# A change to a kernel

A Trainium2 kernel in Tile. Each change is traced through the code before it is run; then its result is given, and at the end why.

## The reference

~~~python
import jax, jax.numpy as jnp
from jax import lax
import numpy as np
D_MODEL = 1024
BATCH = 1
SEQ = 2048
DEPTH = 1
CHUNK = 64
HEAD_DIM = 64
N_HEADS_A = 8
N_HEADS_B = 8
D_A = N_HEADS_A * HEAD_DIM
D_B = N_HEADS_B * HEAD_DIM
D_MIX = D_A + D_B
N_LEFT_CHUNKS = 8
BAND_CHUNKS = N_LEFT_CHUNKS + 1
REL_CLIP = 128
Q_BLOCK = 128
D_FF = 2816
CONV_WIDTH = 3
LN_EPS = 1e-5
DEEPNORM_ALPHA = (2.0 * DEPTH) ** 0.25
DEEPNORM_BETA = (8.0 * DEPTH) ** -0.25
PROJ_COLS = 3 * D_A + N_HEADS_A + 3 * D_B
SPLITS = (D_A, 2 * D_A, 3 * D_A, 3 * D_A + N_HEADS_A,
          3 * D_A + N_HEADS_A + D_B, 3 * D_A + N_HEADS_A + 2 * D_B)
kernel_name = "hymba_style_fox_chunkband_convffn_deepnorm"
def layer_norm(x, g, b):
    xf = x.astype(jnp.float32)
    mu = jnp.mean(xf, axis=-1, keepdims=True)
    var = jnp.mean(jnp.square(xf - mu), axis=-1, keepdims=True)
    y = (xf - mu) * lax.rsqrt(var + LN_EPS)
    return (y * g.astype(jnp.float32) + b.astype(jnp.float32)).astype(x.dtype)
def split_heads(t, n_heads):
    b, s, _ = t.shape
    return t.reshape(b, s, n_heads, HEAD_DIM).transpose(0, 2, 1, 3)
def forgetting_attention(q, k, v, log_f):
    b, h, s, d = q.shape
    n_blk = s // Q_BLOCK
    cum = jnp.cumsum(log_f.astype(jnp.float32), axis=-1)
    q_blocks = q.reshape(b, h, n_blk, Q_BLOCK, d).transpose(2, 0, 1, 3, 4)
    c_blocks = cum.reshape(b, h, n_blk, Q_BLOCK).transpose(2, 0, 1, 3)
    starts = jnp.arange(n_blk, dtype=jnp.int32) * Q_BLOCK
    k_pos = jnp.arange(s, dtype=jnp.int32)
    scale = d ** -0.5
    def one_block(args):
        qb, cb, start = args
        logits = jnp.einsum('bhqd,bhkd->bhqk', qb, k).astype(jnp.float32) * scale
        logits = logits + cb[..., :, None] - cum[..., None, :]
        q_pos = start + jnp.arange(Q_BLOCK, dtype=jnp.int32)
        causal = k_pos[None, :] <= q_pos[:, None]
        logits = jnp.where(causal, logits, -jnp.inf)
        p = jax.nn.softmax(logits, axis=-1)
        return jnp.einsum('bhqk,bhkd->bhqd', p.astype(v.dtype), v)
    out = lax.map(one_block, (q_blocks, c_blocks, starts))
    return out.transpose(1, 2, 0, 3, 4).reshape(b, h, s, d)
def chunked_band_attention(q, k, v, rel_bias):
    b, h, s, d = q.shape
    n_c = s // CHUNK
    band = BAND_CHUNKS * CHUNK
    qc = q.reshape(b, h, n_c, CHUNK, d)
    pad = ((0, 0), (0, 0), (N_LEFT_CHUNKS, 0), (0, 0), (0, 0))
    kp = jnp.pad(k.reshape(b, h, n_c, CHUNK, d), pad)
    vp = jnp.pad(v.reshape(b, h, n_c, CHUNK, d), pad)
    band_idx = np.arange(n_c)[:, None] + np.arange(BAND_CHUNKS)[None, :]
    k_band = kp[:, :, band_idx].reshape(b, h, n_c, band, d)
    v_band = vp[:, :, band_idx].reshape(b, h, n_c, band, d)
    dist = (N_LEFT_CHUNKS * CHUNK + np.arange(CHUNK)[:, None]) - np.arange(band)[None, :]
    rel_idx = np.clip(dist, -REL_CLIP, REL_CLIP) + REL_CLIP
    bias = rel_bias.astype(jnp.float32)[:, rel_idx]
    valid = (np.arange(n_c)[:, None] + np.arange(band)[None, :] // CHUNK) >= N_LEFT_CHUNKS
    logits = jnp.einsum('bhcqd,bhckd->bhcqk', qc, k_band).astype(jnp.float32) * (d ** -0.5)
    logits = logits + bias[None, :, None, :, :]
    logits = jnp.where(valid[None, None, :, None, :], logits, -jnp.inf)
    p = jax.nn.softmax(logits, axis=-1)
    out = jnp.einsum('bhcqk,bhckd->bhcqd', p.astype(v.dtype), v_band)
    return out.reshape(b, h, s, d)
def token_mixer(x, w_in, b_forget, rel_bias, w_out):
    b, s, _ = x.shape
    proj = x @ w_in
    q_a, k_a, v_a, f_a, q_b, k_b, v_b = jnp.split(proj, SPLITS, axis=-1)
    log_f = jax.nn.log_sigmoid((f_a + b_forget).astype(jnp.float32)).transpose(0, 2, 1)
    y_a = forgetting_attention(split_heads(q_a, N_HEADS_A), split_heads(k_a, N_HEADS_A),
                               split_heads(v_a, N_HEADS_A), log_f)
    y_b = chunked_band_attention(split_heads(q_b, N_HEADS_B), split_heads(k_b, N_HEADS_B),
                                 split_heads(v_b, N_HEADS_B), rel_bias)
    y = jnp.concatenate([y_a, y_b], axis=1)
    y = y.transpose(0, 2, 1, 3).reshape(b, s, D_MIX)
    return y @ w_out
def conv_ffn(x, w_up, conv_w, conv_b, w_down):
    s = x.shape[1]
    u = x @ w_up
    u_pad = jnp.pad(u, ((0, 0), (CONV_WIDTH - 1, 0), (0, 0)))
    u = sum(u_pad[:, j:j + s, :] * conv_w[j] for j in range(CONV_WIDTH)) + conv_b
    value, gate = jnp.split(u, 2, axis=-1)
    return (value * jax.nn.gelu(gate)) @ w_down
def setup_inputs(seed: int = 0) -> dict:
    key = jax.random.key(seed)
    ks = jax.random.split(key, 16)
    f32 = jnp.float32
    x = jax.random.normal(ks[0], (BATCH, SEQ, D_MODEL), f32)
    col_scale = np.ones((PROJ_COLS,), np.float32)
    col_scale[2 * D_A:3 * D_A] = DEEPNORM_BETA
    col_scale[SPLITS[5]:] = DEEPNORM_BETA
    w_in = jax.random.normal(ks[1], (DEPTH, D_MODEL, PROJ_COLS), f32) * (D_MODEL ** -0.5) * jnp.asarray(col_scale)
    b_forget = jax.random.uniform(ks[2], (DEPTH, N_HEADS_A), f32, 2.0, 5.0)
    rel_bias = jax.random.normal(ks[3], (DEPTH, N_HEADS_B, 2 * REL_CLIP + 1), f32) * 0.5
    w_out = jax.random.normal(ks[4], (DEPTH, D_MIX, D_MODEL), f32) * (D_MIX ** -0.5) * DEEPNORM_BETA
    ln1_g = 1.0 + 0.05 * jax.random.normal(ks[5], (DEPTH, D_MODEL), f32)
    ln1_b = 0.02 * jax.random.normal(ks[6], (DEPTH, D_MODEL), f32)
    w_up = jax.random.normal(ks[7], (DEPTH, D_MODEL, 2 * D_FF), f32) * (D_MODEL ** -0.5)
    conv_w = jax.random.normal(ks[8], (DEPTH, CONV_WIDTH, 2 * D_FF), f32) * (CONV_WIDTH ** -0.5)
    conv_b = 0.02 * jax.random.normal(ks[9], (DEPTH, 2 * D_FF), f32)
    w_down = jax.random.normal(ks[10], (DEPTH, D_FF, D_MODEL), f32) * (D_FF ** -0.5) * DEEPNORM_BETA
    ln2_g = 1.0 + 0.05 * jax.random.normal(ks[11], (DEPTH, D_MODEL), f32)
    ln2_b = 0.02 * jax.random.normal(ks[12], (DEPTH, D_MODEL), f32)
    return {"x": x, "w_in": w_in, "b_forget": b_forget, "rel_bias": rel_bias, "w_out": w_out,
            "ln1_g": ln1_g, "ln1_b": ln1_b, "w_up": w_up, "conv_w": conv_w, "conv_b": conv_b,
            "w_down": w_down, "ln2_g": ln2_g, "ln2_b": ln2_b}
def reference(x, w_in, b_forget, rel_bias, w_out, ln1_g, ln1_b, w_up, conv_w, conv_b,
              w_down, ln2_g, ln2_b):
    for l in range(DEPTH):
        mix = token_mixer(x, w_in[l], b_forget[l], rel_bias[l], w_out[l])
        x = layer_norm(DEEPNORM_ALPHA * x + mix, ln1_g[l], ln1_b[l])
        ffn = conv_ffn(x, w_up[l], conv_w[l], conv_b[l], w_down[l])
        x = layer_norm(DEEPNORM_ALPHA * x + ffn, ln2_g[l], ln2_b[l])
    return x
_drawn_inputs = setup_inputs
def setup_inputs(seed=0):
    import zlib
    import numpy as np
    out = dict(_drawn_inputs(seed))
    spreads = {}
    factors = {'rel_bias': 7.119, 'conv_b': 6.395, 'ln2_b': 2.892}
    for name, (base, spread) in spreads.items():
        noise = np.random.default_rng([zlib.crc32(name.encode()), seed]).standard_normal(out[name].shape)
        drawn = base * np.exp(spread * noise) if base else spread * noise
        out[name] = __import__('jax').numpy.asarray(drawn.astype(out[name].dtype))
    for name, factor in factors.items():
        out[name] = (out[name] * factor).astype(out[name].dtype)
    return out
~~~

## The kernel

This version passes the check below. Parts that the changes do not touch are left out, as marked.

~~~python
import collections
import itertools
from contextlib import ExitStack
import concourse.bass as bass
import concourse.tile as tile
from concourse import mybir
from concourse._compat import with_exitstack
from concourse.masks import make_identity
F32 = mybir.dt.float32
F32R = mybir.dt.float32r
BF16 = mybir.dt.bfloat16
AF = mybir.ActivationFunctionType
ALU = mybir.AluOpType
AX = mybir.AxisListType
PSUM = bass.MemoryType.PSUM
DRAM = bass.MemoryType.DRAM
P = 128
S = 2048
D = 1024
KT = D // P
HD = 64
NP = 8
CH = 512
HS = S // 2
NCH = S // CH
TQ = CH // P
D_FF = 2816
NF = D_FF // P
BAND = 640
MROW = 96
ALPHA = 2.0 ** 0.25
EPS = 1e-5
SCALE = HD ** -0.5
NEG = -1e30
LOWEST = -3e38
PT = 3
RATE1, RATE2 = 1.2, 0.78
KV, NKB, NSUM = 5, 7, 4
DLY_E = 8
VAT = (1, 1)
WFREE = 8
LAG_P = 3
HP = 1
LAG_S = 4
LAG_R = 14
UNIT = 1.0
UNITB = 1.0
DACC, YB = 3, 1
SLOTS_A, SLOTS_B = 56, 44
HELD = 8
UP_ORDER = (1, 6, 7, 5, 2, 3, 4)
UP_SUMS = {6: ((1, 0),), 7: ((2, 1),), 5: ((1, 1), (3, 2)), 2: ((0, 0),), 3: ((1, 1),), 4: ((2, 2),)}
ADD, SUB = ALU.add, ALU.subtract
DOWN = {
    1: ((0, 0), (1, 1), ADD, (0, 0), (1, 1), ADD, ((1, 1, ADD), (0, 0, ADD))),
    2: ((1, 0), (1, 1), ADD, (0, 0), None, None, ((1, 0, ADD), (1, 1, SUB))),
    3: ((0, 0), None, None, (0, 1), (1, 1), SUB, ((0, 1, ADD), (1, 1, ADD))),
    4: ((1, 1), None, None, (1, 0), (0, 0), SUB, ((0, 0, ADD), (1, 0, ADD))),
    5: ((0, 0), (0, 1), ADD, (1, 1), None, None, ((0, 0, SUB), (0, 1, ADD))),
    6: ((1, 0), (0, 0), SUB, (0, 0), (0, 1), ADD, ((1, 1, ADD),)),
    7: ((0, 1), (1, 1), SUB, (1, 0), (1, 1), ADD, ((0, 0, ADD),)),
}
DOWN_ORDER = (
    ((3,), ((0, 1), (1, 1)), ((0, 1), (1, 1)), ()),
    ((6,), ((0, 0),), ((0, 0), (0, 1)), ()),
    ((1,), ((1, 0),), ((0, 0), (1, 1)), ()),
    ((2, 4), (), ((0, 0), (1, 0)), ((1, 0),)),
    ((5,), (), ((1, 1),), ((0, 0),)),
    ((7,), (), ((1, 0), (1, 1)), ((0, 1), (1, 1))),
)
AHEAD_L, AHEAD_P, RESERVE = 5, 2, 16
DLY_V, DLY_R, DLY_Z = 24, 16, 16
TURN = 2
BIAS = 3
UPFIX = 0
GELUS = 2
YT, YK = 0.6, 0.44
FPOS = 2, 4, 6, 8
XPOS = 8, 5, 3, 1
def f32(ap):
    return ap.bitcast(F32)
@with_exitstack
def hymba_layer(
    ctx: ExitStack,
    tc: tile.TileContext,
    x: bass.AP,
    xT: bass.AP,
    w_qk: bass.AP,
    w_v: bass.AP,
    w_f: bass.AP,
    b_f: bass.AP,
    band: bass.AP,
    band_t: bass.AP,
    w_out: bass.AP,
    ln1: bass.AP,
    w_up: bass.AP,
    conv: bass.AP,
    w_down: bass.AP,
    ln2: bass.AP,
    out: bass.AP,
):
    nc = tc.nc
    def tl(pool, shape, dt, tag, bufs=None):
        return pool.tile(shape, dt, tag=tag, name=tag, bufs=bufs)
    consts = ctx.enter_context(tc.tile_pool(name="consts", bufs=1))
    dram = ctx.enter_context(tc.tile_pool(name="dram", bufs=1, space=DRAM))
    ident = tl(consts, [P, P], F32, "ident")
    make_identity(nc, ident)
    ident_b = tl(consts, [P, P], BF16, "ident_b")
    nc.vector.tensor_copy(ident_b, ident)
    ident_r = tl(consts, [P, P], F32R, "ident_r")
    nc.vector.tensor_copy(ident_r, ident)
    causal_b = tl(consts, [P, P], BF16, "causal_b")
    nc.gpsimd.memset(causal_b, 0.0)
    nc.gpsimd.affine_select(
        out=causal_b, in_=causal_b, compare_op=ALU.is_ge, fill=NEG,
        base=0, pattern=[[-1, P]], channel_multiplier=1,
    )
    causal_t = tl(consts, [P, 2 * P], BF16, "causal_t")
    nc.gpsimd.memset(causal_t, 0.0)
# ... lines 121 to 131 left out
    for s in range(2):
# ... lines 133 to 136 left out
        nc.vector.tensor_copy(r, o)
        ones_s.append(r)
    sel = tl(consts, [4, P], F32R, "sel")
    sel_f = tl(consts, [4, P], F32, "sel_f")
# ... lines 141 to 155 left out
    cum_d = tl(dram, [8, 2, S], F32, "cum_d")
    sum_d = tl(dram, [NP, NCH, 2, CH], F32, "sum_d")
    rec_d = tl(dram, [NP, NCH, 2, 2, CH], F32, "rec_d")
    y_d = tl(dram, [NP, P, S], F32, "y_d")
    x1_d = tl(dram, [S, D], F32, "x1_d")
    h_d = tl(dram, [NF, P, S], F32, "h_d")
    x1t_d = tl(dram, [NCH, KT, P, CH], F32, "x1t_d")
    halo = tl(consts, [P, 2, NF, 2], F32, "halo")
    cw = tl(consts, [P, 2, NF, 4], F32, "cw")
    nc.sync.dma_start(cw, conv)
    def split(hi, lo, src, hi_eng, lo_eng):
        if hi_eng is nc.scalar:
            nc.scalar.activation(hi, src, AF.Copy)
        else:
            hi_eng.tensor_copy(hi, src)
        lo_eng.tensor_tensor(lo, src, f32(hi), op=ALU.subtract)
    def mm3(acc, wh, wl, mh, ml, first, last):
        nc.tensor.matmul(acc, wh, mh, start=first, stop=False)
        nc.tensor.matmul(acc, wh, ml, start=False, stop=False)
        nc.tensor.matmul(acc, wl, mh, start=False, stop=last)
    class Slots:
        def __init__(self):
            self.now, self.free, self.held = 0, [], {}
        def add(self, pool, n):
            self.free += [(0, (pool, f"slot{i}")) for i in range(n)]
        def get(self, dt=F32):
            self.now += 1
            pool, tag = slot = self.free.pop(0)[1]
            tile = tl(pool, [P, CH], dt, tag)
            self.held[id(tile)] = slot, tile
            return tile
        def put(self, *tiles, delay=0):
            self.free += [(self.now + delay, self.held.pop(id(t))[0]) for t in tiles]
            self.free.sort(key=lambda x: x[0])
    class Banks:
        def __init__(self):
            self.pools, self.n = [], 0
        def add(self, pool, n):
            self.pools += [pool] * n
            self.n = 0
        def get(self):
            self.n += 1
            return tl(self.pools[(self.n - 1) % len(self.pools)], [P, CH], F32, "acc")
    class Choice:
        def __init__(self):
            self.dve = self.pool = 0.0
        def spend(self, dve):
            self.dve += dve
        def fixed(self, eng):
            if eng is nc.vector:
                self.dve += 0.6
            else:
                self.pool += 1.23
            return eng
        def engine(self):
            if self.dve + 0.6 <= self.pool + 1.23 + BIAS:
                self.dve += 0.6
                return nc.vector
            self.pool += 1.23
            return nc.gpsimd
        def tick(self, t):
            self.dve, self.pool = max(0.0, self.dve - t), max(0.0, self.pool - t)
    choice = Choice()
    def load_weights(src, mem):
        raws = [mem.get() for _ in range(2)]
        for n in range(2):
            half = f32(raws[n]).rearrange("p (k m) -> p k m", m=P)
            nc.sync.dma_start(half, src[:, KT // 2 * n : KT // 2 * (n + 1)])
        return raws
    def split_weights(raws, mem):
        ws = []
        for raw in raws:
            ws.append((mem.get(F32R), mem.get(F32R)))
            split(*ws[-1], f32(raw), nc.scalar, nc.gpsimd)
            mem.put(raw)
        return ws
    def weights(src, mem):
        return split_weights(load_weights(src, mem), mem)
    def part(ws, k):
        ks = slice(k % (KT // 2) * P, (k % (KT // 2) + 1) * P)
        return [w[:, ks] for w in ws[k // (KT // 2)]]
    def run_all(work):
        for _ in work:
            pass
    class Stream:
        def __init__(self, work):
            self.work, self.length = work, 0.0
        def step(self):
            t = next(self.work, None)
            self.length += t or 0.0
            return t is not None
    def weave(a, dense, rate):
        done, start = 0.0, dense.length
        for unit in a:
            done += unit
            while dense.length - start < done * rate and dense.step():
                pass
    def projection(mem, banks, state):
        xs = {}
        def load_tokens(c):
            for k in range(KT):
                raw = mem.get()
                nc.sync.dma_start(raw, xT[:, k, c * CH : (c + 1) * CH])
                xs[k, c] = mem.get(F32R), mem.get(F32R)
                split(*xs[k, c], raw, nc.scalar, nc.vector)
                mem.put(raw)
# ... lines 262 to 304 left out
        ahead = weights(w_qk[0, 0], mem)
# ... lines 306 to 365 left out
    def attention_pools(st):
        side = "right"
        def pool(name, bufs, space=bass.MemoryType.SB):
            return st.enter_context(tc.tile_pool(name=name, bufs=bufs, space=space, side=side))
        yp, pp, sm, qp = pool("a_y", 1), pool("a_p", 3), pool("a_sm", 4), pool("a_q", 2)
        kv, cst = pool("a_kv", KV), pool("a_cst", 1)
        ps = pool("a_ps", 2, PSUM), pool("a_pt", 2, PSUM), pool("a_py", YB, PSUM)
        KB = []
        for n in range(NKB):
            t = tl(cst, [P, CH], F32R, f"kb{n}")
            nc.gpsimd.memset(f32(t[HD:P]), 0.0)
            nc.gpsimd.memset(f32(t[MROW : MROW + 1]), 1.0)
            KB.append(t)
        QB = []
        for n in range(2):
            t = tl(cst, [P, CH], F32R, f"qb{n}")
            nc.vector.memset(f32(t[HD:P]), 0.0)
            nc.vector.memset(f32(t[HD : HD + 2]), 1.0)
            QB.append(t)
        return yp, pp, sm, qp, kv, *ps, KB, QB
    def attention(pools, chunks, ready):
        yp, pp, sm, qp, kv, ps_s, ps_t, ps_y, KB, QB = pools
        loads = 0
        steps = 0
# ... lines 390 to 420 left out
        def maxima(p, s, c, head, qs):
# ... lines 422 to 425 left out
            KR = HD + 2
# ... lines 427 to 470 left out
        def logits(p, s, c, head, qs, acc, n, j):
            fox = p < 4
            qa, qb = qs
            KM = MROW + 1
# ... lines 475 to 509 left out
        def join(s, y, yt):
            hs = slice(HD * s, HD * s + HD)
            sw = tl(yp, [P, CH], F32, "sw", 1)
            nc.scalar.activation(sw[hs], y[HD - HD * s : P - HD * s], AF.Copy)
            nc.vector.tensor_tensor(yt[hs], y[hs], sw[hs], op=ALU.add)
# ... lines 515 to 533 left out
        def scale(p, c, yt):
            rr = tl(yp, [4, CH], F32R, "row", 1)
            nc.sync.dma_start(f32(rr), rec_d[p, c].rearrange("s l t -> (s l) t"))
            rb = tl(ps_s, [P, CH], F32, "sc")
            nc.tensor.matmul(rb, sel, rr, start=True, stop=True)
            nc.vector.tensor_tensor(yt, rb, yt, op=ALU.mult)
            nc.sync.dma_start(y_d[p, :, c * CH : (c + 1) * CH], yt)
        work = [(p, s, c) for p in range(NP) for s in range(2) for c in chunks]
# ... lines 542 to 544 left out
        later = []
# ... lines 546 to 560 left out
        def run_later(until):
            while later and later[0][0] <= until:
                later.pop(0)[1]()
        def defer(lag, fn):
            later.append((now + lag, fn))
            later.sort(key=lambda x: x[0])
        def weigh(y, v, ph, pl, w, first, last):
            nc.tensor.matmul(y[:, w], v, ph, start=first, stop=False)
            nc.tensor.matmul(y[:, w], v, pl, start=False, stop=last)
        def close(p, s, c, y, acc):
            if s == 0:
                yts[p, c] = tl(yp, [P, CH], F32, "yt", 3)
                sums[p, c] = acc
            join(s, y, yts[p, c])
            if s == 1:
                defer(LAG_S, lambda: finish(p, c, (sums[p, c], acc)))
                defer(LAG_R, lambda: scale(p, c, yts[p, c]))
        hd, qs, ahead = start(0)
        run_all(ahead)
        for i, (p, s, c) in enumerate(work):
# ... lines 581 to 592 left out
            for n, j in enumerate(order):
                run_later(now)
                tile_of = logits(p, s, c, hd, qs, acc, n, j)
                last = n == len(order) - 1
                defer(LAG_P, lambda y=y, t=tile_of, n=n, last=last: weigh(y, *t, n == 0, last))
                if last:
                    defer(LAG_P, lambda p=p, s=s, c=c, y=y, acc=acc: close(p, s, c, y, acc))
                while done * len(order) < pieces * (n + 1):
                    next(ahead, None)
                    done += 1
                now += 1
                yield UNIT if p < 4 else UNITB
            run_all(ahead)
            hd, qs = nhd, nqs
        while later:
            now += 1
            run_later(now)
    class Step:
        def __init__(self, load, prepare, multiply, slots, time):
            self.load, self.prepare, self.multiply = load, prepare, multiply
            self.slots, self.time = slots, time
    def out_steps(c, mem, zp, banks, state, done):
        cs = slice(c * CH, (c + 1) * CH)
        ys, before = [], []
        def turn(m, z0):
            z, stt = state["z"], state["stt"]
            zt = f32(z0)
            tps = banks.get()
            for t in range(TQ):
                nc.tensor.transpose(tps[:, t * P : t * P + P], zt[:, t * P : t * P + P], ident)
            mem.put(z0)
            j, d = m // 4, m % 4 * P
            for t in range(TQ):
                nc.scalar.activation(f32(z[t][j])[:, d : d + P], tps[:, t * P : t * P + P], AF.Copy)
                if m % 4 == 3:
                    nc.vector.bn_stats(stt[:, t, j], f32(z[t][j]))
        def product_step(m):
            ws = []
            def load():
                if m == 0:
                    for k in range(KT):
                        ys.append(mem.get())
                        nc.sync.dma_start(ys[k], y_d[k, :, cs])
                ws.extend(load_weights(w_out[m], mem))
            def prepare():
                ws[:] = split_weights(ws, mem)
                if m == 0:
                    for k, raw in enumerate(ys):
                        ys[k] = mem.get(F32R), mem.get(F32R)
                        split(*ys[k], raw, nc.scalar, nc.vector)
                        mem.put(raw)
            def multiply():
                if m == 0:
                    state["z"] = [[mem.get() for _ in range(2)] for _ in range(TQ)]
                    state["stt"] = tl(zp, [P, TQ, 2, 6], F32, "bn", 2)
                acc = banks.get()
                for k in range(KT):
                    mm3(acc, *part(ws, k), *ys[k], k == 0, k == KT - 1)
                    yield 0.65
                    if before and k == TURN:
                        turn(*before.pop())
                        yield 0.4
                mem.put(*sum(ws, ()))
                z0 = mem.get()
                zt = f32(z0)
                nc.sync.dma_start(zt, xT[:, m, cs])
                nc.vector.scalar_tensor_tensor(zt, zt, ALPHA, acc, op0=ALU.mult, op1=ALU.add)
                before.append((m, z0))
                if m == KT - 1:
                    mem.put(*sum(ys, ()))
                    turn(*before.pop())
                    yield 0.4
                    done()
            return Step(load, prepare, multiply, 3 if m else 19, 5.4)
        return [product_step(m) for m in range(KT)]
    def scale_add(z, scale, bias, eng):
        if eng is nc.vector:
            nc.vector.scalar_tensor_tensor(z, z, scale, bias, op0=ALU.mult, op1=ALU.add)
        else:
            nc.scalar.activation(z, z, AF.Copy, scale=scale)
            eng.tensor_tensor(z, z, bias, op=ALU.add)
    def out_norm(c, mem, zp, banks, sink, gains, state):
        z = state["z"]
        mv = tl(zp, [P, TQ, 2], F32, "mv", 2)
        sd = tl(zp, [P, TQ], F32, "sd", 2)
        for t in range(TQ):
            nc.vector.bn_aggr(mv[:, t], state["stt"][:, t])
        nc.scalar.activation(sd, mv[:, :, 1], AF.Sqrt, bias=eps_t)
        nc.vector.reciprocal(sd, sd)
        for t in range(TQ):
            for j in range(2):
                zj = f32(z[t][j])
                nc.vector.scalar_tensor_tensor(zj, zj, mv[:, t, 0:1], f32(gains[j]), op0=ALU.subtract, op1=ALU.mult)
                scale_add(zj, sd[:, t : t + 1], f32(gains[2 + j]), nc.gpsimd if j else nc.vector)
                r0 = c * CH + t * P
                nc.sync.dma_start(x1_d[r0 : r0 + P, CH * j : CH * j + CH], zj)
            yield YT
        for k in range(KT):
            tps = banks.get()
            for t in range(TQ):
                zk = f32(z[t][k // 4])[:, k % 4 * P : k % 4 * P + P]
                nc.tensor.transpose(tps[:, t * P : t * P + P], zk, ident)
            z0 = mem.get()
            zt = f32(z0)
            nc.scalar.activation(zt, tps, AF.Copy)
            sink(k, zt)
            mem.put(z0)
            if k % 4 == 3:
                mem.put(*(z[t][k // 4] for t in range(TQ)))
            yield YK
    def convolve(v, src, s, f, before):
        w0, w1, w2, cb = (cw[:, s, f, n : n + 1] for n in range(4))
        nc.scalar.activation(v, src, AF.Identity, bias=cb, scale=w2)
        nc.vector.scalar_tensor_tensor(v[:, 1:], src[:, : CH - 1], w1, v[:, 1:], op0=ALU.mult, op1=ALU.add)
        nc.vector.scalar_tensor_tensor(v[:, 2:], src[:, : CH - 2], w0, v[:, 2:], op0=ALU.mult, op1=ALU.add)
        if before is not None:
            nc.vector.scalar_tensor_tensor(v[:, 0:2], before, w0, v[:, 0:2], op0=ALU.mult, op1=ALU.add)
            nc.vector.scalar_tensor_tensor(v[:, 0:1], before[:, 1:2], w1, v[:, 0:1], op0=ALU.mult, op1=ALU.add)
    def gate(f, c, value, g, mem):
        nc.scalar.activation(f32(g), f32(g), AF.Gelu_apprx_tanh)
        nc.vector.tensor_mul(f32(value), f32(value), f32(g))
        nc.sync.dma_start(h_d[f, :, c * CH : (c + 1) * CH], f32(value))
        mem.put(value, g, delay=DLY_V)
    class Pipeline:
        def __init__(self, mem, steps, chores):
            self.mem, self.steps, self.chores = mem, steps, chores
            self.loaded = self.prepared = 0
        def ahead(self, i):
            steps = self.steps
            while self.loaded < min(len(steps), i + AHEAD_L + 1):
                need = steps[self.loaded].slots
                if self.loaded > i + AHEAD_P and len(self.mem.free) < need + RESERVE:
                    break
                steps[self.loaded].load()
                self.loaded += 1
            while self.prepared < min(self.loaded, i + AHEAD_P + 1):
                steps[self.prepared].prepare()
                self.prepared += 1
        def run(self):
            for i, step in enumerate(self.steps):
                self.ahead(i)
                choice.tick(step.time)
                run_all(step.multiply() or ())
                if self.chores:
                    self.chores.popleft()()
            while self.chores:
                self.chores.popleft()()
    def nothing():
        pass
    def ffn_up2(ca, fs, mem, banks):
        HK = KT // 2
        xs = {}
        before, steps = [], []
        def subtract(o, x, y):
            choice.engine().tensor_tensor(f32(o), f32(x), f32(y), op=ALU.subtract)
        def tokens_step(k):
            b = {}
            def load():
                for n in UP_ORDER:
                    xs[n, k] = mem.get(F32R), mem.get(F32R)
                for i in range(2):
                    for q in range(2):
                        b[i, q] = mem.get()
                        nc.sync.dma_start(f32(b[i, q]), x1t_d[ca + q, HK * i + k])
            def prepare():
                t1, t2, t3, t4 = ts = [mem.get() for _ in range(4)]
                subtract(t1, b[0, 1], b[0, 0])
                subtract(t2, b[1, 1], t1)
                subtract(t3, b[1, 1], b[0, 1])
                subtract(t4, b[1, 0], t2)
                for n, src in zip((1, 6, 7, 5, 2, 3, 4), (b[0, 0], t2, t3, t1, b[1, 0], b[1, 1], t4)):
                    split(*xs[n, k], f32(src), nc.scalar, choice.engine())
                mem.put(*b.values(), *ts)
            return Step(load, prepare, nothing, 22, 0)
        def half(src):
            return src.rearrange("p (k m) -> p k m", m=P)
        def outputs(f, r):
            choice.spend(7.7)
            c = [[f32(r[2 * i + j]) for j in range(2)] for i in range(2)]
            for q in range(2):
                vs = []
                for s in range(2):
                    last = c[s][0][:, CH - 2 :] if q else halo[:, s, f] if ca else None
                    vs.append(mem.get())
                    convolve(f32(vs[s]), c[s][q], s, f, last)
                gate(f, ca + q, *vs, mem)
            if ca + 2 < NCH:
                for s in range(2):
                    nc.vector.tensor_copy(halo[:, s, f], c[s][1][:, CH - 2 :])
            mem.put(*r.values(), delay=DLY_R)
        def block_steps(f):
            a, s, r = {}, {}, {}
            def weight_sum(o, x, y, op):
                if o not in s:
                    s[o] = mem.get()
                choice.engine().tensor_tensor(f32(s[o]), f32(x), f32(y), op=op)
                return s[o]
            operand = {
                1: lambda: a[0, 0],
                6: lambda: weight_sum(2, weight_sum(1, a[1, 0], a[1, 1], ALU.add), a[0, 0], ALU.subtract),
                7: lambda: weight_sum(3, a[0, 0], a[1, 0], ALU.subtract),
                5: lambda: s[1],
                2: lambda: a[0, 1],
                3: lambda: weight_sum(2, a[0, 1], s[2], ALU.subtract),
                4: lambda: a[1, 1],
            }
            def last_used(n):
                used = {7: (a, (0, 0), a, (1, 0), s, 3), 5: (s, 1), 3: (a, (0, 1), s, 2), 4: (a, (1, 1))}.get(n, ())
                return [d[i] for d, i in zip(used[::2], used[1::2])]
            def product_step(n):
                ops = []
                def load():
                    if n == UP_ORDER[0]:
                        for i in range(2):
                            for j in range(2):
                                a[i, j] = mem.get()
                                nc.sync.dma_start(half(f32(a[i, j])), w_up[f, :, i, HK * j : HK * j + HK])
                def prepare():
                    src = operand[n]()
                    ops.extend((mem.get(F32R), mem.get(F32R)))
                    split(*ops, f32(src), nc.scalar, choice.fixed(nc.gpsimd) if UPFIX else choice.engine())
                    mem.put(*last_used(n))
                def multiply():
                    acc = banks.get()
                    for k in range(HK):
                        ks = slice(P * k, P * k + P)
                        mm3(acc, *(o[:, ks] for o in ops), *xs[n, k], k == 0, k == HK - 1)
                    mem.put(*ops)
                    if f == fs[-1]:
                        mem.put(*(o for k in range(HK) for o in xs[n, k]))
                    if n == 1:
                        r[0] = mem.get()
                        nc.scalar.activation(f32(r[0]), acc, AF.Copy)
                    for o, u in UP_SUMS.get(n, ()):
                        choice.spend(0.65)
                        if o not in r:
                            r[o] = mem.get()
                        nc.vector.tensor_tensor(f32(r[o]), acc, f32(r[u]), op=ALU.add)
                    if n == UP_ORDER[-1]:
                        outputs(f, r)
                return Step(load, prepare, multiply, 4, 2.6)
            return [product_step(n) for n in UP_ORDER]
        return [tokens_step(k) for k in range(HK)], [x for f in fs for x in block_steps(f)]
    def ffn_down2(ca, mem, zp, banks, gains, later, end):
        HF = NF // 2
        h, w, zs, accs = {}, {}, {}, {}
        done = set()
        stt = [tl(zp, [P, TQ, 2, 6], F32, "bn2", 4) for _ in range(2)]
        def residual(i, j):
            for t in range(TQ):
                z = zs[i, j, t] = mem.get()
                r0 = (ca + i) * CH + t * P
                nc.sync.dma_start(f32(z), x1_d[r0 : r0 + P, CH * j : CH * j + CH])
        def combine(u, v, op, eng):
            src, tmp = f32(u), []
            if v is not None:
                tmp = [mem.get()]
                src = f32(tmp[0])
                choice.engine().tensor_tensor(src, f32(u), f32(v), op=op)
            hi, lo = mem.get(F32R), mem.get(F32R)
            split(hi, lo, src, nc.scalar, choice.fixed(eng))
            mem.put(*tmp)
            return hi, lo
        def add(n, t):
            for i, j, op in DOWN[n][6]:
                z = f32(zs[i, j, t])
                scale = 1.0 if (i, j, t) in done else ALPHA
                done.add((i, j, t))
                choice.spend(0.66)
                nc.vector.scalar_tensor_tensor(z, z, scale, accs[n, t], op0=ALU.mult, op1=op)
        def finish(i, ts):
            mv = tl(zp, [P, TQ, 2], F32, "mv2", 2)
            sd = tl(zp, [P, TQ], F32, "sd2", 2)
            for t in ts:
                for j in range(2):
                    choice.spend(0.6)
                    nc.vector.bn_stats(stt[i][:, t, j], f32(zs[i, j, t]))
                nc.vector.bn_aggr(mv[:, t], stt[i][:, t])
                yield
            tt = slice(ts[0], ts[-1] + 1)
            nc.scalar.activation(sd[:, tt], mv[:, tt, 1], AF.Sqrt, bias=eps_t)
            nc.vector.reciprocal(sd[:, tt], sd[:, tt])
            for t in ts:
                for j in range(2):
                    z = f32(zs[i, j, t])
                    nc.vector.scalar_tensor_tensor(z, z, mv[:, t, 0:1], f32(gains[j]),
                                                   op0=ALU.subtract, op1=ALU.mult)
                    choice.spend(0.7)
                    eng = nc.vector if len(ts) == 1 else choice.engine()
                    scale_add(z, sd[:, t : t + 1], f32(gains[2 + j]), eng)
                    r0 = (ca + i) * CH + t * P
                    nc.sync.dma_start(out[r0 : r0 + P, CH * j : CH * j + CH], z)
                    mem.put(zs[i, j, t], delay=DLY_Z)
                yield
        held = []
        def product_step(g, k, n):
            ns, blocks, rows, used = DOWN_ORDER[g]
            (i0, j0), u2, aop, (k0, l0), v2, bop, _ = DOWN[n]
            ops = []
            def load():
                for i, j in ((i0, j0), u2) if u2 else ((i0, j0),):
                    if (i, j, k) not in h:
                        h[i, j, k] = mem.get()
                        cs = slice((ca + i) * CH, (ca + i + 1) * CH)
                        nc.sync.dma_start(f32(h[i, j, k]), h_d[HF * j + k, :, cs])
                if n == ns[0]:
                    for i, j in rows:
                        w[g, k, i, j] = mem.get()
                        r0 = (HF * i + k) * P
                        nc.sync.dma_start(f32(w[g, k, i, j]), w_down[r0 : r0 + P, CH * j : CH * j + CH])
            def prepare():
                ops.extend(combine(h[i0, j0, k], u2 and h[(*u2, k)], aop, nc.vector))
                ops.extend(combine(w[g, k, k0, l0], v2 and w[(g, k, *v2)], bop, nc.gpsimd))
                if n == ns[-1]:
                    mem.put(*(w.pop((g, k, *b)) for b in rows), *(h.pop((*b, k)) for b in used))
            def multiply():
                if k == 0:
                    for t in range(TQ):
                        accs[n, t] = banks.get()
                    if n == ns[0]:
                        for i, j in blocks:
                            residual(i, j)
                        if ns == (5,):
                            later(finish(1, range(TQ)), 2 * TQ + 1)
                hold = end and ns == (7,) and k >= HF - HELD
                if hold:
                    held.append(ops)
                for t in range(TQ):
                    sl = slice(t * P, t * P + P)
                    if not hold:
                        mm3(accs[n, t], *(o[:, sl] for o in ops[:2]), *ops[2:], k == 0, k == HF - 1)
                    elif k == HF - 1:
                        for o in held:
                            mm3(accs[n, t], o[0][:, sl], o[1][:, sl], *o[2:], False, o is ops)
                    if k == HF - 1:
                        add(n, t)
                        if hold:
                            run_all(finish(0, [t]))
                if not hold:
                    mem.put(*ops)
                if k == HF - 1 and ns == (7,) and not end:
                    later(finish(0, range(TQ)), 2 * TQ + 1)
            return Step(load, prepare, multiply, 4, 2.6)
        return [product_step(g, k, n) for g, o in enumerate(DOWN_ORDER) for k in range(HF) for n in o[0]]
    with ExitStack() as st:
        small = st.enter_context(tc.tile_pool(name="small", bufs=1))
        zp = small
        mem, banks = Slots(), Banks()
        mem.add(st.enter_context(tc.tile_pool(name="d_s", bufs=1)), SLOTS_A)
        banks.add(st.enter_context(tc.tile_pool(name="d_ps", bufs=DACC, space=PSUM)), DACC)
        bf_t = tl(small, [8, 1], F32, "bf_t")
        nc.sync.dma_start(bf_t, b_f)
        gains = []
        def to_dram(c):
            return lambda k, zt: nc.sync.dma_start(x1t_d[c, k], zt)
        state = {"groups": 0}
        def dense_work():
            yield from projection(mem, banks, state)
            for n in range(4):
                gains.append(mem.get())
                src = ln1[n // 2, n % 2 * CH : n % 2 * CH + CH]
                nc.sync.dma_start(gains[n], src.partition_broadcast(P))
            for c in range(2):
                part = {}
                for step in out_steps(c, mem, zp, banks, part, nothing):
                    step.load()
                    step.prepare()
                    yield from step.multiply()
                yield from out_norm(c, mem, zp, banks, to_dram(c), gains, part)
        dense = Stream(dense_work())
        def projected(groups):
            while state["groups"] < groups:
                dense.step()
        with ExitStack() as inner:
            projected(1)
            pools = attention_pools(inner)
            weave(attention(pools, [0, 1], lambda p: projected(p // 2 + 1)), dense, RATE1)
            weave(attention(pools, [2, 3], lambda p: projected(4 + p // 2 + 1)), dense, RATE2)
        while dense.step():
            pass
        side = dict(side="right")
        mem.add(st.enter_context(tc.tile_pool(name="r_s", bufs=1, **side)), SLOTS_B)
        banks.add(st.enter_context(tc.tile_pool(name="r_ps", bufs=8 - DACC, space=PSUM, **side)), 8 - DACC)
        chores = collections.deque()
        def later(work, n):
            chores.extend([lambda: next(work, None)] * n)
        def load_norms():
            for n in range(4):
                nc.sync.dma_start(f32(gains[n]), ln2[n // 2, n % 2 * CH : n % 2 * CH + CH].partition_broadcast(P))
        def normed(c, state):
            def done():
                later(out_norm(c, mem, zp, banks, to_dram(c), gains, state), KT + TQ + 1)
                if c == NCH - 1:
                    chores.append(load_norms)
            return done
        first, up01 = ffn_up2(0, range(NF), mem, banks)
        second, up23 = ffn_up2(2, range(NF), mem, banks)
        outs = []
        for c in range(2, NCH):
            state = {}
            outs.append(out_steps(c, mem, zp, banks, state, normed(c, state)))
        for n, i in enumerate(FPOS):
            outs[0].insert(i, first[n])
        down01 = ffn_down2(0, mem, zp, banks, gains, later, False)
        for n, i in zip(range(4), XPOS):
            down01.insert(len(down01) - i, second[n])
        down23 = ffn_down2(2, mem, zp, banks, gains, later, True)
        work = Pipeline(mem, outs[0] + up01 + outs[1] + down01 + up23 + down23, chores)
        work.run()
def _pack(inputs):
    import numpy as np
    g = {k: np.asarray(v) for k, v in inputs.items()}
    x = g["x"][0]
    w_in = g["w_in"][0]
    nA = 3 * 512 + 8
    cols = {
        0: (0, 512, 1024),
        1: (nA, nA + 512, nA + 1024),
    }
    def kt(w):
        return w.reshape(KT, P, w.shape[1]).transpose(1, 0, 2)
    w_qk = np.stack([
        np.stack([kt(w_in[:, cols[p // 4][j] + P * (p % 4) :][:, :P]) for j in range(2)])
        for p in range(NP)
    ])
    w_v = np.stack([kt(w_in[:, cols[i][2] + 256 * j :][:, :256]) for i in range(2) for j in range(2)])
    w_f = kt(w_in[:, 1536:1544])
    d = (BAND - P) + np.arange(P)[:, None] - np.arange(BAND)[None, :]
    band = g["rel_bias"][0][:, np.clip(d, -128, 128) + 128]
    d = np.arange(2 * P)[None, :] - np.arange(P)[:, None]
    band_t = g["rel_bias"][0][:, np.clip(d, -128, 128) + 128]
    w_up = g["w_up"][0].reshape(KT, P, 2, NF, P).transpose(3, 1, 2, 0, 4)
    conv = np.concatenate([g["conv_w"][0], g["conv_b"]], axis=0)
    conv = conv.reshape(4, 2, NF, P).transpose(3, 1, 2, 0)
    arrays = {
        "x": x,
        "xT": kt(x.T),
        "w_qk": w_qk,
        "w_v": w_v,
        "w_f": w_f,
        "b_f": g["b_forget"][0][:, None],
        "band": band,
        "band_t": band_t,
        "w_out": g["w_out"][0].reshape(KT, P, KT, P).transpose(2, 1, 0, 3),
        "ln1": np.concatenate([g["ln1_g"], g["ln1_b"]], axis=0),
        "w_up": w_up,
        "conv": conv,
        "w_down": g["w_down"][0],
        "ln2": np.concatenate([g["ln2_g"], g["ln2_b"]], axis=0),
    }
    return {k: np.ascontiguousarray(v) for k, v in arrays.items()}
def kernel(**inputs):
    import concourse.bacc as bacc
    from concourse.bass_utils import run_bass_kernel_spmd
    nc = bacc.Bacc("TRN2", target_bir_lowering=False, num_devices=1)
    arrays, args = {}, []
    for name, a in _pack(inputs).items():
        arrays[f"in_{name}_dram"] = a
        args.append(
            nc.dram_tensor(f"in_{name}_dram", a.shape, mybir.dt.from_np(a.dtype), kind="ExternalInput").ap()
        )
    args.append(nc.dram_tensor("out_dram", (S, D), F32, kind="ExternalOutput").ap())
    with tile.TileContext(nc) as tc:
        hymba_layer(tc, *args)
    r = run_bass_kernel_spmd(nc, [arrays], core_ids=[0])
    return r.results[0]["out_dram"].reshape(1, S, D)
~~~

## The check

Each version is built for the chip and then run in the instruction-level simulator with its race detector on. The run must end, and the outputs must be finite and agree with the reference within bounds. A version can fail by a data race, a semaphore race, a deadlock, NaN or inf, wrong values, a read of memory that it has not written, or a refusal by the build. The simulator fills memory that was never written with NaN and refuses most reads of bytes that still belong to an earlier tile. Tile gives a tile its slot at its first write; tiles of one tag take their slots in the order in which the code first writes them, while other ready work may be reordered; a deadlock over slots is found when the kernel is built. The race detector takes semaphore waits and drains, with what follows from them, as order. Queue order serves between TensorE's matmuls and transposes, except in the row-tile case below; on another engine it does not order a compute instruction's write after an earlier compute instruction's read, whatever the distance. It also counts as data races, when nothing orders them, two engines on one PSUM bank and 32-partition quadrant, reads included; two matmuls from different row tiles of one tiling mode into one bank and quadrant; and two Pool instructions in which different Q7 cores both read or both write the same 16 partitions, the cores being counted from each operand's start partition. A wait on an engine's compute instruction covers its earlier compute instructions. Most reads of SBUF or PSUM bytes last written under another tensor's name are refused, padding included.

## Change 1, to the kernel above

~~~diff
--- before.py
+++ after.py
@@ -46,7 +46,7 @@
 UNIT = 1.0
 UNITB = 1.0
 DACC, YB = 3, 1
-SLOTS_A, SLOTS_B = 56, 44
+SLOTS_A, SLOTS_B = 54, 46
 HELD = 8
 UP_ORDER = (1, 6, 7, 5, 2, 3, 4)
 UP_SUMS = {6: ((1, 0),), 7: ((2, 1),), 5: ((1, 1), (3, 2)), 2: ((0, 0),), 3: ((1, 1),), 4: ((2, 2),)}
@@ -75,7 +75,8 @@
 UPFIX = 0
 GELUS = 2
 YT, YK = 0.6, 0.44
-FPOS = 2, 4, 6, 8
+FPOS = 5, 6, 7, 8
+OLEAD = 8
 XPOS = 8, 5, 3, 1
 def f32(ap):
     return ap.bitcast(F32)
@@ -717,8 +718,8 @@
         def __init__(self, mem, steps, chores):
             self.mem, self.steps, self.chores = mem, steps, chores
             self.loaded = self.prepared = 0
-        def ahead(self, i):
-            steps = self.steps
+        def ahead(self, i, most=None):
+            steps = self.steps[:most]
             while self.loaded < min(len(steps), i + AHEAD_L + 1):
                 need = steps[self.loaded].slots
                 if self.loaded > i + AHEAD_P and len(self.mem.free) < need + RESERVE:
@@ -733,21 +734,22 @@
                 self.ahead(i)
                 choice.tick(step.time)
                 run_all(step.multiply() or ())
-                if self.chores:
-                    self.chores.popleft()()
+                for _ in range(2 if i < 7 else 1):
+                    if self.chores:
+                        self.chores.popleft()()
             while self.chores:
                 self.chores.popleft()()
     def nothing():
         pass
-    def ffn_up2(ca, fs, mem, banks):
+    def ffn_up2(ca, fs, mem, banks, before):
         HK = KT // 2
         xs = {}
-        before, steps = [], []
         def subtract(o, x, y):
             choice.engine().tensor_tensor(f32(o), f32(x), f32(y), op=ALU.subtract)
         def tokens_step(k):
             b = {}
             def load():
+                before(ca + 1, HK + k)
                 for n in UP_ORDER:
                     xs[n, k] = mem.get(F32R), mem.get(F32R)
                 for i in range(2):
@@ -944,35 +946,16 @@
         nc.sync.dma_start(bf_t, b_f)
         gains = []
         def to_dram(c):
-            return lambda k, zt: nc.sync.dma_start(x1t_d[c, k], zt)
+            def sink(k, zt):
+                nc.sync.dma_start(x1t_d[c, k], zt)
+                written.add((c, k))
+            return sink
+        written = set()
+        def before(c, k):
+            while (c, k) not in written:
+                chores.popleft()()
         state = {"groups": 0}
-        def dense_work():
-            yield from projection(mem, banks, state)
-            for n in range(4):
-                gains.append(mem.get())
-                src = ln1[n // 2, n % 2 * CH : n % 2 * CH + CH]
-                nc.sync.dma_start(gains[n], src.partition_broadcast(P))
-            for c in range(2):
-                part = {}
-                for step in out_steps(c, mem, zp, banks, part, nothing):
-                    step.load()
-                    step.prepare()
-                    yield from step.multiply()
-                yield from out_norm(c, mem, zp, banks, to_dram(c), gains, part)
-        dense = Stream(dense_work())
-        def projected(groups):
-            while state["groups"] < groups:
-                dense.step()
-        with ExitStack() as inner:
-            projected(1)
-            pools = attention_pools(inner)
-            weave(attention(pools, [0, 1], lambda p: projected(p // 2 + 1)), dense, RATE1)
-            weave(attention(pools, [2, 3], lambda p: projected(4 + p // 2 + 1)), dense, RATE2)
-        while dense.step():
-            pass
-        side = dict(side="right")
-        mem.add(st.enter_context(tc.tile_pool(name="r_s", bufs=1, **side)), SLOTS_B)
-        banks.add(st.enter_context(tc.tile_pool(name="r_ps", bufs=8 - DACC, space=PSUM, **side)), 8 - DACC)
+        beats = 0
         chores = collections.deque()
         def later(work, n):
             chores.extend([lambda: next(work, None)] * n)
@@ -985,19 +968,55 @@
                 if c == NCH - 1:
                     chores.append(load_norms)
             return done
-        first, up01 = ffn_up2(0, range(NF), mem, banks)
-        second, up23 = ffn_up2(2, range(NF), mem, banks)
+        def dense_work():
+            yield from projection(mem, banks, state)
+            for n in range(4):
+                gains.append(mem.get())
+                src = ln1[n // 2, n % 2 * CH : n % 2 * CH + CH]
+                nc.sync.dma_start(gains[n], src.partition_broadcast(P))
+            for c in range(2):
+                part = {}
+                for step in out_steps(c, mem, zp, banks, part, normed(c, part)):
+                    step.load()
+                    step.prepare()
+                    for t in step.multiply():
+                        yield t
+                        if chores and not beat(3):
+                            chores.popleft()()
+        def beat(n):
+            nonlocal beats
+            beats += 1
+            return beats % n
+        dense = Stream(dense_work())
+        def projected(groups):
+            while state["groups"] < groups:
+                dense.step()
+        with ExitStack() as inner:
+            projected(1)
+            pools = attention_pools(inner)
+            weave(attention(pools, [0, 1], lambda p: projected(p // 2 + 1)), dense, RATE1)
+            weave(attention(pools, [2, 3], lambda p: projected(4 + p // 2 + 1)), dense, RATE2)
+        side = dict(side="right")
+        mem.add(st.enter_context(tc.tile_pool(name="r_s", bufs=1, **side)), SLOTS_B)
+        banks.add(st.enter_context(tc.tile_pool(name="r_ps", bufs=8 - DACC, space=PSUM, **side)), 8 - DACC)
+        first, up01 = ffn_up2(0, range(NF), mem, banks, before)
+        second, up23 = ffn_up2(2, range(NF), mem, banks, before)
         outs = []
         for c in range(2, NCH):
             state = {}
             outs.append(out_steps(c, mem, zp, banks, state, normed(c, state)))
+        outs = outs[0] + outs[1]
+        lead = outs[:OLEAD]
         for n, i in enumerate(FPOS):
-            outs[0].insert(i, first[n])
+            lead.insert(n + i, first[n])
         down01 = ffn_down2(0, mem, zp, banks, gains, later, False)
         for n, i in zip(range(4), XPOS):
             down01.insert(len(down01) - i, second[n])
         down23 = ffn_down2(2, mem, zp, banks, gains, later, True)
-        work = Pipeline(mem, outs[0] + up01 + outs[1] + down01 + up23 + down23, chores)
+        work = Pipeline(mem, lead + up01 + outs[OLEAD:] + down01 + up23 + down23, chores)
+        work.ahead(0, 1)
+        while dense.step():
+            pass
         work.run()
 def _pack(inputs):
     import numpy as np
~~~

### Trace

1. Hunks, in order.
 - `SLOTS_A, SLOTS_B = 54, 46`: slot tags in `d_s` and `r_s`, 2 KiB per partition each.
 - `FPOS = 5, 6, 7, 8`, `OLEAD = 8`: positions of the token steps.
 - `ahead(self, i, most=None)`: slices the step list.
 - `run`: two chores per step while `i < 7`.
 - `ffn_up2(..., before)`: the dead lists go, and a call `before(ca + 1, HK + k)` precedes each token load.
 - `to_dram`: `sink` also records `(c, k)` in `written`.
 - `dense_work`: `out_norm` moves from an inline `yield from` into `chores`, popped every third yield.
 - The tail: `r_s` and `r_ps` are opened, and step 0 loaded and prepared, before the dense stream is drained. `lead` replaces `outs[0]`.

2. Space. 54 + 46 = 100 slots, as 56 + 44 was. In the attention phase the left side shrinks by 4 KiB. The right-hand pools open only after `inner` closes. PSUM is 3 + 2 + 2 + 1 = 8 banks, then 3 + 5 = 8. Neither grows.

3. Names. `outputs` calls `convolve`, whose `before` is its own parameter. `out_steps` has its own `before = []`. The list removed from `ffn_up2` had no printed reader. `written`, `chores`, `beats` and `normed` are bound before the stream first steps. `steps[:None]` is the whole list, and `nonlocal beats` finds the outer `beats = 0`.

4. Do the 54 slots suffice in `dense_work` now that chunk 0's norm overlaps chunk 1's products? At chunk 1, a middle m: gains 4, chunk 0 `z` 8, chunk 1 `z` 8, split `ys` 16, weights 4, pending `z0` 1, chore `z0` 1, making 42. The raw/split transition adds about one. That is below 54. The projection's slot use is partly left out (`projection`), so its own peak under 54 cannot be formed.

5. Small tiles. `bn` has 2 buffers. Chunk 1's first `bn_stats` comes at m = 3 while chunk 0's are held, so two are live. Chunk 2's first write comes in the pipeline at m = 3, after chunk 1's `bn_aggr` has been issued (step 6 counts this). `mv` and `sd` never have more than two live.

6. Are the `x1t_d` reads traced after their writes? `tokens_step(k)` reads chunks `ca`, `ca+1` at k and 4+k. The last written of those is `(ca+1, 4+k)`, since chores are first-in first-out. The list is m0..m4, T0, m5, T1, m6, T2, m7, T3. `self.ahead(0)` reaches index 5, and `before(1, 4)` pops chunk 1's four norm calls and five transposes, leaving 4 of 13 calls. `work.ahead(0, 1)` touches only index 0, so no token load precedes the drained stream. For `second`, chunk 3's calls finish early in `down01`, long before positions 8, 5, 3, 1 from its end. The DMA write and read are then in Tile's program order and get a completion wait. `x1_d` reads come later still.

7. `y_d` reads. Step 0 of `lead` reads chunk 2 after both weaves have run `while later:` to the end, so `scale` has issued those writes. Chunks 0 and 1 are written in the first weave. The stream reaches `out_steps` only after all projection groups; removing norm yields moves only chunk 1's steps, not chunk 0's. The second weave already follows the first.

8. Slot peak in the pipeline. At i = 9: gains 4, `ys` 16, `z` 8, `z0` 1, token splits 42, m7 weights 4 = 75. Loading T3 takes 18, making 93. Its preparation takes 4 temporaries, making 97, then returns 8, making 89. At i = 10 the first up step loads unconditionally: 4, making 93, and preparation takes 2, making 95; m7's later gets follow puts. The limit is 100, so `self.free.pop(0)` is not reached empty.

9. PSUM inside the dense multiply. One `acc` stays open while three chores and one `turn` may take a bank. `d_ps` has 3 slots; one is held and two are released and reused in turn, each `tps` being copied out before the next chore. Slots come from the free ones, so no cycle appears. `before` pops chores only between multiplies.

10. Bank rotation after `r_ps` is added. `banks.add` resets `n = 0` with positions 0..2 in `d_ps` and 3..7 in `r_ps`. In the old order the gets before `down01` were 16 + 154 + 8 + 16 = 194, position 2 mod 8. Product 3 then holds positions 2..5 for eleven steps, while chunk 3's transposes take 6, 7, 0, 1, 2, 3, 4: two slots were free in each pool.

11. The new order adds D gets from the drain and 8 for chunk 1's `out_norm`. The 8 vanish mod 8, leaving position 2 + D. Would some D fail? At position 0 the four held are 0..3, so all of `d_ps` is held; the transpose after down step 7 would want it. At position 7 the same occurs a step later. Its copy feeds `z0` slots reused by later loads, so a deadlock could follow. These are D = 5 or 6 mod 8. Positions 1 to 6 leave a slot in each pool.

12. D depends on the projection's yields, which are left out. A rough count: projection about 520, two chunks of products about 90, weaves reaching about 578 of 610. That leaves the stream near m = 2 of chunk 1: five accumulators, six or seven turns and about seven chore transposes, D near 18 or 19, position 4 or 5. The estimate is loose, but it lands on a safe position.

13. Other engine matters. No new operand type appears. The chores use the same transposes, copies and DMAs. `load_norms` is still queued only for chunk 3, behind its `out_norm`, so the gains are overwritten after their last reader.

14. Weighing. No certain fault was found. The riskiest new access is the early `x1t_d` read, closed by `while (c, k) not in written: chores.popleft()()`. The remaining risk is the bank alignment of step 11, a deadlock on two of eight residues, which the estimate avoids. The forecast is that the version passes.

Verdict before the run: it passes the check (chance of passing: 77 in 100).

### Result

The version passed the check.

## Why change 1 passed

A near version produced NaN or inf:

~~~text
NonfiniteError: x1t_d_112 has 65536 nan elements, 100%
~~~

From that version to this one:

~~~diff
--- before.py
+++ after.py
@@ -719,6 +719,6 @@
             self.mem, self.steps, self.chores = mem, steps, chores
             self.loaded = self.prepared = 0
-        def ahead(self, i):
-            steps = self.steps
+        def ahead(self, i, most=None):
+            steps = self.steps[:most]
             while self.loaded < min(len(steps), i + AHEAD_L + 1):
                 need = steps[self.loaded].slots
@@ -742,8 +742,7 @@
     def nothing():
         pass
-    def ffn_up2(ca, fs, mem, banks):
+    def ffn_up2(ca, fs, mem, banks, before):
         HK = KT // 2
         xs = {}
-        before, steps = [], []
         def subtract(o, x, y):
             choice.engine().tensor_tensor(f32(o), f32(x), f32(y), op=ALU.subtract)
@@ -751,4 +750,5 @@
             b = {}
             def load():
+                before(ca + 1, HK + k)
                 for n in UP_ORDER:
                     xs[n, k] = mem.get(F32R), mem.get(F32R)
@@ -947,5 +947,12 @@
         gains = []
         def to_dram(c):
-            return lambda k, zt: nc.sync.dma_start(x1t_d[c, k], zt)
+            def sink(k, zt):
+                nc.sync.dma_start(x1t_d[c, k], zt)
+                written.add((c, k))
+            return sink
+        written = set()
+        def before(c, k):
+            while (c, k) not in written:
+                chores.popleft()()
         state = {"groups": 0}
         beats = 0
@@ -990,11 +997,9 @@
             weave(attention(pools, [0, 1], lambda p: projected(p // 2 + 1)), dense, RATE1)
             weave(attention(pools, [2, 3], lambda p: projected(4 + p // 2 + 1)), dense, RATE2)
-        while dense.step():
-            pass
         side = dict(side="right")
         mem.add(st.enter_context(tc.tile_pool(name="r_s", bufs=1, **side)), SLOTS_B)
         banks.add(st.enter_context(tc.tile_pool(name="r_ps", bufs=8 - DACC, space=PSUM, **side)), 8 - DACC)
-        first, up01 = ffn_up2(0, range(NF), mem, banks)
-        second, up23 = ffn_up2(2, range(NF), mem, banks)
+        first, up01 = ffn_up2(0, range(NF), mem, banks, before)
+        second, up23 = ffn_up2(2, range(NF), mem, banks, before)
         outs = []
         for c in range(2, NCH):
@@ -1010,4 +1015,7 @@
         down23 = ffn_down2(2, mem, zp, banks, gains, later, True)
         work = Pipeline(mem, lead + up01 + outs[OLEAD:] + down01 + up23 + down23, chores)
+        work.ahead(0, 1)
+        while dense.step():
+            pass
         work.run()
 def _pack(inputs):
~~~

Tile orders a DRAM read behind writes traced before it, so the risky place is the first read of `x1t_d`. `lead` is m0..m4, T0, m5, T1, m6, T2, m7, T3, and `self.ahead(0)` loads indices 0 to 5, T0 included. When the stream ends, `done()` has just queued all 13 `out_norm` calls of chunk 1 and none has been popped.

In this version T0's load first runs `before(1, 4)`. Its `while (c, k) not in written` pops four norm calls and five transposes, so every slice T0 reads has its write traced ahead of it. The four calls left are popped by `run`, two after step 0 and two after step 1, before T1 is loaded at i = 2, so `before` pops nothing for T1 to T3. `work.ahead(0, 1)` keeps token loads out of the early call, before the stream is drained.

The near version has neither the function `before` nor `written`; its `before` in `ffn_up2` is only an unused list. There `ahead(0)` traces T0's loads before any chunk 1 transpose. Chunk 0's 13 calls are finished: chunk 1's multiply gives 72 yields, up to 24 pops. Chunk 1's slices are therefore unwritten, and no dependency points forward to a later write. The message's 65536 elements at 100% equal one slice, P × CH = 128 × 512. Likely it is `x1t_d[1, 0]`; the message does not name the index. The deciding rule, that a read needs an earlier traced write, comes from the code's trace order, and the message shows its breach.

On a chip. No chip run of this version is shown, and a pass in the simulator leaves that open.

The trace in hindsight. The forecast was right. Step 6 decided it: T0 at index 5, `before(1, 4)`, nine calls popped and four left all recount. Step 5 is false in "while chunk 0's are held, so two are live": the first `out_norm` call issues all four `bn_aggr`, and it is popped at chunk 1's third yield, before any chunk 1 `bn_stats`. Step 8's 75, 93, 97, 89 and 95 recount, as do step 10's 194 and step 11's residues. Step 12 rested on a guess over the left-out projection. Step 4 left the projection's own peak open. The pass settles that 54 slots suffice and that no bank deadlock arises at the actual position; it does not give that position, and the two bad residues were not run.

To carry over. When produced DRAM data moves from inline code into a queue of chores, find the first lookahead load that reads it and count whether every write has been traced by then. A guard that drains the queue must also not be reached before the queue is filled.
